# A change to a kernel

A Trainium2 kernel in raw Bass. Each change is traced through the code before it is run; then its result is given, and at the end why.

## The inputs

From the reference program:

~~~python
D_MODEL = 1024
BATCH = 1
SEQ = 256
DEPTH = 2
N_MIXERS = 3
GRID_W = 64
Q_BLOCK = 128
EPS = 1e-6
D_FF = 2816
FFN_RES = 0.5
DIFF_HEAD_DIM = 64
DIFF_HEADS = D_MODEL // (2 * DIFF_HEAD_DIM)
ROPE_THETA = 500000.0
ROPE_DIMS = DIFF_HEAD_DIM // 4
NA_HEAD_DIM = 64
NA_HEADS = D_MODEL // NA_HEAD_DIM
NA_WIN_H = 8
NA_WIN_W = 16
GQA_HEAD_DIM = 64
GQA_Q_HEADS = D_MODEL // GQA_HEAD_DIM
GQA_KV_HEADS = GQA_Q_HEADS // 4
AXIAL_THETA = 10000.0
N_A = len(range(0, DEPTH, N_MIXERS))
N_B = len(range(1, DEPTH, N_MIXERS))
N_C = len(range(2, DEPTH, N_MIXERS))
DEPTH_2 = 1
HEAD_DIM = 64
N_MOBA_HEADS = 8
N_FOX_HEADS = 8
MOBA_WIDTH = N_MOBA_HEADS * HEAD_DIM
FOX_WIDTH = N_FOX_HEADS * HEAD_DIM
MOBA_BLOCK = 256
MOBA_TOPK = 3
Q_CHUNK = 128
ROPE_DIM = HEAD_DIM // 4
D_FF_2 = 11 * D_MODEL // 4
CONV_WIDTH = 3
NORM_EPS = 1e-6
N_BRANCH = 2
NEG_INF = -1e30
IN_SPLITS = (MOBA_WIDTH, MOBA_WIDTH, MOBA_WIDTH, FOX_WIDTH, FOX_WIDTH, FOX_WIDTH, N_FOX_HEADS, N_BRANCH * D_MODEL)
def setup_inputs(seed=0):
    out = dict(first_inputs(seed))
    for name, value in second_inputs(seed + 1).items():
        if name != "x":
            out[name + "_2"] = value
    return out
def setup_inputs(seed=0):
    import zlib
    import numpy as np
    out = dict(_drawn_inputs(seed))
    spreads = {}
    factors = {'attn_norm_g_2': 8.0,
     'b_forget_2': 8.0,
     'b_gate_2': 5.538,
     'moba_q_norm_g_2': 8.0,
     'moba_k_norm_g_2': 8.0,
     'fox_q_norm_g_2': 8.0,
     'fox_k_norm_g_2': 8.0,
     'ffn_norm_g_2': 6.829,
     'ffn_conv_b_2': 8.0}
    for name, (base, spread) in spreads.items():
        noise = np.random.default_rng([zlib.crc32(name.encode()), seed]).standard_normal(out[name].shape)
        drawn = base * np.exp(spread * noise) if base else spread * noise
        out[name] = __import__('jax').numpy.asarray(drawn.astype(out[name].dtype))
    for name, factor in factors.items():
        out[name] = (out[name] * factor).astype(out[name].dtype)
    return out
~~~

## The kernel

This version passes the check below. Parts that the changes do not touch are left out, as marked.

~~~python
from contextlib import ExitStack
import concourse.bass as bass
from concourse import mybir
F32 = mybir.dt.float32
F32R = mybir.dt.float32r
ALU = mybir.AluOpType
ACT = mybir.ActivationFunctionType
AX_X = mybir.AxisListType.X
P = 128
S = 256
NT = S // P
D = 1024
KT = D // P
# ... lines 14 to 17 left out
RING = 6
DMA2 = 32
UP = KT // 2
# ... lines 21 to 23 left out
GW = 64
GR = S // GW
NAH = 16
MASKED = -1e30
TAPS = 3
NAP = 16
SPLIT = (0, 1, 3, 4, 5, 7, 8, 11)
XB = [sum(8 if q in SPLIT or q == 6 else 4 for q in range(r)) for r in range(12)]
# ... lines 32 to 34 left out
C_ID, C_ROPE, C_CAUS, C_TRI, C_HEAD, C_END = 0, 128, 192, 320, 832, 840
C_WIN, C_ALL = C_END, C_END + 512
B_ATTN, B_FFN, B_SUB, B_CONV, B_END = 0, 8, 16, 17, 17 + 4 * 22
def build(nc, x, norm_g, ffn1_wg, ffn1_wu, ffn1_wd, ffn2_wg, ffn2_wu, ffn2_wd, diff_w_in, diff_w_out,
# ... lines 39 to 43 left out
    with ctx:
        def sb(name, shape, dt=F32):
# ... lines 46 to 59 left out
        kT = sb("kT", [P, KT, S])
# ... lines 61 to 84 left out
        nmx = sb("nmx", [P, 2, 2])
# ... lines 86 to 98 left out
        ident = cst[:, C_ID:C_ID + P]
# ... lines 100 to 111 left out
        nab = aux[:, 0:4096].rearrange("p (a w k) -> p a w k", a=8, w=4)
        win = aux[:, 4096:4608].rearrange("p (w k) -> p w k", w=4)
        vwin = aux[:, 4096:8192].rearrange("p (w c) -> p w c", w=4)
        qB = qo[:].rearrange("p (a w k) -> p a w k", a=8, w=4)
        qblk = aux[:, 4096:6144].rearrange("p (t c) -> p t c", t=NT)
        exw = ex[:].rearrange("p b c (q k) -> p (b c) q k", q=2)
        aTw = aT[:].rearrange("p b (d q) k -> p b d q k", d=2)[:, :, 0]
# ... lines 119 to 126 left out
        ps = ctx.enter_context(nc.psum_tensor("ps", [P, 8, 512], F32))
        Y, Z = 0, 4
# ... lines 129 to 147 left out
        s_xl = sem("xt_lo")
# ... lines 149 to 158 left out
        s_qv = sem("chunk_evac_dve")
# ... lines 160 to 165 left out
        s_sc = sem("scores_done")
        s_mx = sem("max_done")
# ... lines 168 to 170 left out
        s_ate = sem("probsT_ready")
# ... lines 172 to 220 left out
        def bank(b, t=0, w=2):
# ... lines 222 to 231 left out
        def hi(act, n0, it=0):
            if isinstance(it, int) and n0 + RING * it >= N_UNITS:
                return
            s = slot(n0)
            act.wait_ge(s_dma[s], DMA2 * (n0 // RING + 1) + DMA2 * it)
            act.wait_ge(s_used, n0 + 1 + RING * it)
            nc.scalar.copy(whi[:, s], raw[:, s]).then_inc(s_hi, 1)
        def lo(dve, n0, it=0):
            if isinstance(it, int) and n0 + RING * it >= N_UNITS:
                return
            s = slot(n0)
            dve.wait_ge(s_hi, n0 + 1 + RING * it)
            nc.vector.tensor_tensor(wlo[:, s], raw[:, s], whi[:, s].bitcast(F32), ALU.subtract).then_inc(s_lo, 1)
# ... lines 245 to 252 left out
        def rounded_first(pe, r, ins, s):
            pe.wait_ge(s_xh, XB[r] + 1)
# ... lines 255 to 259 left out
            pe.wait_ge(s_xl, XB[r] + 1)
# ... lines 261 to 264 left out
        def rounded_part(pe, n0, r, j, t):
            s, c, o = slot(n0 + j), slice(t * P, (t + 1) * P), ps[:, Y + t]
            pe.wait_ge(s_hi, n0 + j + 1)
            pe.wait_ge(s_xh, XB[r] + 4 * t + j + 1)
# ... lines 269 to 273 left out
        def rest_part(pe, n0, r, j, t):
            s, c, o = slot(n0 + j), slice(t * P, (t + 1) * P), ps[:, Y + t]
            pe.wait_ge(s_xl, XB[r] + 4 * t + j + 1)
# ... lines 277 to 281 left out
        def turn_half(pe, r, t, b):
# ... lines 283 to 286 left out
            if t:
                pe.wait_ge(s_xl, XB[r] + 2 * b + 2)
# ... lines 289 to 375 left out
        def last_rows(pe, n0, acts, base, ready=None):
# ... lines 377 to 415 left out
        def split_dve(dve, r, gain, t, b):
            for k in range(4):
                if k % 2 == 0:
                    dve.wait_ge(s_xh, XB[r] + 4 * t + 2 * b + k // 2 + 1)
                c = slice(t * P, (t + 1) * P)
                ins = nc.vector.scalar_tensor_tensor(
                    out=xlo[:, 4 * b + k, c], in0=turned(t, 4 * b + k), scalar=gain(4 * b + k),
                    in1=xhi[:, 4 * b + k, c].bitcast(F32), op0=ALU.mult, op1=ALU.subtract)
                if k % 2:
                    ins.then_inc(s_xl, 1)
        def out_act(act, r, half, base, step, gain=1.0):
            for t in range(NT):
                act.wait_ge(s_tr, TB[r] + 2 * half + t + 1)
                nc.scalar.activation(xhi[:, UP * half:UP * (half + 1), t * P:(t + 1) * P],
                                     ps[:, base + step * t].rearrange("p (k c) -> p k c", c=P), ACT.Copy,
                                     scale=gain).then_inc(s_xh, 1)
        def out_dve(dve, r, half, base, step, gain=1.0):
            for t in range(NT):
                dve.wait_ge(s_xh, XB[r] + 2 * half + t + 1)
                hi_part = xhi[:, UP * half:UP * (half + 1), t * P:(t + 1) * P].bitcast(F32)
                nc.vector.scalar_tensor_tensor(
                    out=xlo[:, UP * half:UP * (half + 1), t * P:(t + 1) * P],
                    in0=ps[:, base + step * t].rearrange("p (k c) -> p k c", c=P), scalar=gain,
                    in1=hi_part, op0=ALU.mult, op1=ALU.subtract).then_inc(s_xl, 1)
# ... lines 440 to 444 left out
        def pre_act(act, r, t):
            nc.scalar.activation(junk, h[:, t], ACT.Square, accum_out=ssx[:, t:t + 1]).then_inc(s_ssx, 1)
            act.wait_ge(s_ssx, 2 * r + t + 1)
        class Steps:
            def __init__(self, eng, s):
                self.eng, self.s, self.n = eng, s, 0
            def done(self, ins):
                ins.then_inc(self.s, 1)
                self.n += 1
                self.eng.wait_ge(self.s, self.n)
        def rstd(steps, out_, ss, n, factor=1.0):
# ... lines 456 to 470 left out
        def post_act(act, q, yt, last, factor, r, gain, nq):
            for idx in range(4):
# ... lines 473 to 479 left out
                nc.scalar.activation(sqa[:, i * 512:(i + 1) * 512], ps[:, Y + idx], ACT.Square,
                                     scale=D ** -0.5 / factor, accum_out=ssy[:, t, i:i + 1]).then_inc(s_ssy, 1)
            next_act(act, r, gain, nq, last)
        def zero_pool(pool, m, r):
            pool.wait_ge(s_rx, r + 1)
            nc.gpsimd.memset(kT[HD:P], 0.0).then_inc(s_kz, 1)
# ... lines 486 to 500 left out
        def post_dve(dve, steps, q, last, r, gain):
            dve.wait_ge(s_gp, 16 * (q + 1))
            for t in range(NT):
# ... lines 504 to 508 left out
                for i in range(2):
                    nc.vector.scalar_tensor_tensor(out=h[:, t, cols[i]], in0=osb[:, t, cols[i]], scalar=ry[:, t:t + 1],
                                                   in1=h[:, t, cols[i]], op0=ALU.mult, op1=ALU.add).then_inc(s_src, 1)
# ... lines 512 to 528 left out
        def ffn_sp(sp, n0, wg, wu, wd, gain=None, after=None):
# ... lines 530 to 542 left out
        def gate_up(pe, n0, it, units=range(UP)):
            for j in units:
                col_unit(pe, n0 + j, it, j, [Z, Z + 1])
        def ffn_pe_with(pe, f, n0, r, turn, early=False, nr=None, mid=None):
# ... lines 547 to 585 left out
        def ffn_pe(pe, f, n0, r, nr, mid=None):
# ... lines 587 to 597 left out
        def ffn_act(act, f, n0, r):
            b = NCH * f
            LAST = NCH - 1
            def swish(last, base=Z):
                act.wait_ge(s_used, used(last))
                for t in range(NT):
                    nc.scalar.activation(silu[:, t], ps[:, base + t, 0:FC], ACT.Silu, scale=rx[:, t:t + 1]).then_inc(s_si, 1)
            def hidden(c, j):
                if j == 0:
                    act.wait_ge(s_ht, b + c + 1)
                if isinstance(c, int) and c == LAST:
                    nc.scalar.copy(thiB[:, j], ps[:, Z + 2 + j, 0:S]).then_inc(s_hth, 1)
                    return
                rows_used(act, n0, c, j)
                nc.scalar.copy(thi[:, j], ps[:, Z + 2 + j, 0:S] if by_tensor(c) else hT[:, j]).then_inc(s_hth, 1)
# ... lines 613 to 686 left out
        def part_sp(sp, n0, w, cols=(0, 1)):
# ... lines 688 to 691 left out
        def proj_sp(sp, n0, w, cols=(0, 1), late=None):
# ... lines 693 to 701 left out
        def chunk_pe(pe, m, n0, e, units):
            if e >= 2:
                pe.wait_ge(s_qa, 6 * m + e - 1)
                pe.wait_ge(s_qv, 6 * m + e - 1)
            for j in units:
                col_unit(pe, n0 + UP * e + j, 0, j, [chunk_bank(e, t, m) for t in range(NT)])
        def tops_act(act, n0, units=range(UP)):
            for j in units:
                hi(act, n0 + RING + j)
        def tops_dve(dve, n0, units=range(UP)):
            for j in units:
                lo(dve, n0 + RING + j)
        def evac_act(act, m, n0, e, r, order):
# ... lines 715 to 717 left out
            nc.scalar.activation(qkv[:, 0, order[e] * 512:(order[e] + 1) * 512], ps[:, chunk_bank(e, 0, m)], ACT.Copy,
                                 scale=rx[:, 0:1]).then_inc(s_qa, 1)
        def evac_dve(dve, m, n0, e, r, order):
# ... lines 721 to 723 left out
            nc.vector.tensor_scalar(qkv[:, 1, order[e] * 512:(order[e] + 1) * 512], ps[:, chunk_bank(e, 1, m)],
                                    rx[:, 1:2], None, ALU.mult).then_inc(s_qv, 1)
        def part_unit(pe, n0, r, u, half, banks, ii=(0, 1), stop=False):
            pe.wait_ge(s_lo, RING + n0 + u + 1)
            j, s = u % 2, slot(n0 + u)
            pe.wait_ge(s_xl, XB[r] + (2 * j + 2 if r == 6 else 2 * half + 2))
            for i in ii:
                k = UP * half + 2 * j + i
                last = mm3([ps[:, b] for b in banks], xhi[:, k], xlo[:, k], s, i, j == 0 and i == 0, stop and j == 1 and i == 1)
            if ii[-1] == 1:
                last.then_inc(s_used, 1)
        def part_quarter(pe, n0, r, u, at):
            pe.wait_ge(s_lo, RING + n0 + u + 1)
            j, s, i, t = u % 2, slot(n0 + u), at // 2, at % 2
            pe.wait_ge(s_xl, XB[r] + 2 * j + i + 1)
            k, c, o = 2 * j + i, slice(t * P, (t + 1) * P), ps[:, Y + 2 * t]
            nc.tensor.matmul(o, xhi[:, k, c], whi[:, s, i], start=k == 0, stop=False)
            nc.tensor.matmul(o, xhi[:, k, c], wlo[:, s, i], start=False, stop=False)
            last = nc.tensor.matmul(o, xlo[:, k, c], whi[:, s, i], start=False, stop=False)
            if at == 3:
                last.then_inc(s_used, 1)
        def end_rows(pe, n0, r, nr):
            pe.wait_ge(s_xl, XB[r] + (5 if r == 6 else 4))
# ... lines 747 to 753 left out
        NEXW = 6
# ... lines 755 to 771 left out
        def qT_act(act, m):
            for bk in range(4):
                act.wait_ge(s_qt, 6 * m + bk + 1)
                nc.scalar.activation(qT[:, 2 * bk:2 * bk + 2, :].rearrange("p k c -> p (k c)"), ps[:, Y + bk],
                                     ACT.Copy, scale=HD ** -0.5).then_inc(s_qta, 1)
# ... lines 777 to 788 left out
        def attn_pe(pe, m, kind, between):
# ... lines 790 to 793 left out
            else:
                pe.wait_ge(s_qa, 6 * m + 5)
                pe.wait_ge(s_qv, 6 * m + 5)
# ... lines 797 to 812 left out
            def turn(i):
# ... lines 814 to 821 left out
                if i >= 2:
                    pe.wait_ge(s_ate, b + i - 1)
# ... lines 824 to 828 left out
            def pv(i):
                p, t = TASKS[i]
                pe.wait_ge(s_ate, b + i + 1)
                if i == 8:
                    pe.wait_ge(s_qa, 6 * m + 6)
                    pe.wait_ge(s_qv, 6 * m + 6)
# ... lines 835 to 852 left out
        def attn_act(act, m, kind, between):
            b = NTASK * m
            def squares(g):
# ... lines 856 to 859 left out
                for hd in range(4):
                    ins = nc.scalar.activation(sqa[:, t * 512 + hd * P:t * 512 + (hd + 1) * P],
                                               ps[:, pv_bank(half, t), hd * P:(hd + 1) * P], ACT.Square,
                                               accum_out=sso[:, t, 4 * half + hd:4 * half + hd + 1])
                ins.then_inc(s_sq, 1)
            for i in range(NTASK + 2):
                between(i)
                if i >= 2:
# ... lines 868 to 875 left out
                    nc.scalar.copy(dst[:, 0:n, 0:k], src[:, 0:n, 0:k]).then_inc(s_ate, 1)
                if i < NTASK:
                    p, t = TASKS[i]
                    w = keys(kind, t) * P
                    act.wait_ge(s_mx, b + i + 1)
# ... lines 881 to 883 left out
                    for c in range(2):
                        nc.scalar.activation(ex[:, i % NEX, c, 0:w], src[:, c, 0:w], ACT.Exp,
                                             bias=nmx[:, i % 2, c:c + 1],
                                             accum_out=rs[:, t, 2 * p + c:2 * p + c + 1]).then_inc(s_ex, 1)
# ... lines 888 to 891 left out
        def attn_dve(dve, steps, m, kind, between):
# ... lines 893 to 918 left out
            for i in range(NTASK + 1):
                between(i)
                if i in (6, 7) and kind == "b2":
# ... lines 922 to 924 left out
                    nc.vector.tensor_tensor((xhi, xlo)[i - 6][:, UP:KT], cB.unsqueeze(1).broadcast_to([P, 4, S]),
                                            head_row[:, heads].unsqueeze(2).broadcast_to([P, 4, S]), ALU.mult).then_inc(s_fr, 1)
                if i < NTASK:
# ... lines 928 to 930 left out
                    if kind == "b2":
                        own = ps[:, Z + i % 2].rearrange("p (c k) -> p c k", c=2)[:, :, t * P:(t + 1) * P]
                        steps.done(nc.vector.tensor_tensor(own, own, caus.unsqueeze(1).broadcast_to([P, 2, P]), ALU.add))
# ... lines 934 to 936 left out
                    nc.vector.tensor_reduce(nmx[:, i % 2], sc, AX_X, ALU.max, negate=True).then_inc(s_mx, 1)
                if i >= 1 and kind == "diff":
# ... lines 939 to 941 left out
                    steps.done(nc.vector.reciprocal(wgt[:, 0:1], rs[:, t, 2 * p + 1:2 * p + 2]))
                    steps.done(nc.vector.tensor_scalar(wgt[:, 1:2], rs[:, t, 2 * p:2 * p + 1], wgt[:, 0:1], lam[:, 4:5],
                                                       ALU.mult, ALU.mult))
                    nc.vector.scalar_tensor_tensor(out=ex[:, j % NEX, 0], in0=ex[:, j % NEX, 1], scalar=wgt[:, 1:2],
                                                   in1=ex[:, j % NEX, 0], op0=ALU.mult, op1=ALU.add).then_inc(s_a, 1)
# ... lines 947 to 952 left out
            between(NTASK + 1)
# ... lines 954 to 961 left out
        def q_turn_dve(dve, j):
            t, c = j // 2, slice((j % 2) * 512, (j % 2 + 1) * 512)
            if j == 0:
                dve.wait_ge(s_nar, NAP)
                dve.wait_ge(s_qa, 6 + 2)
                dve.wait_ge(s_qv, 6 + 2)
            nc.vector.transpose(qblk[:, t, c], qkv[:, t, c]).then_inc(s_qb, 1)
        def q_move_pool(pool):
            pool.wait_ge(s_kz, 4)
            for t in range(NT):
                pool.wait_ge(s_qb, 2 * t + 2)
                for i in range(4):
                    for q in range(4):
                        c0 = (q // 2) * HD + (2 * t + i // 2) * 16
                        ins = nc.gpsimd.tensor_copy(
                            qB[32 * q:32 * q + 32, :, 2 * (i % 2):2 * (i % 2) + 2, c0:c0 + 16],
# ... lines 978 to 980 left out
        def by_column(rows, bk):
            return (kT[rows, 2 * bk:2 * bk + 2, :].rearrange("p a (c g) -> p a g c", g=GR),
                    ps[rows, Y + bk].rearrange("p (a g c) -> p a g c", a=2, g=GR))
        def na_k_act(act):
            for bk in range(4):
                act.wait_ge(s_qt, 8 + bk + 1)
                nc.scalar.activation(*by_column(slice(HD, P), bk), ACT.Copy, scale=HD ** -0.5).then_inc(s_kta, 1)
# ... lines 988 to 990 left out
                nc.vector.tensor_scalar(*by_column(slice(0, HD), bk), HD ** -0.5, None, ALU.mult).then_inc(s_ktv, 1)
        def na_values(eng, half, tile):
            eng.wait_ge(s_qtd, 1)
            eng.wait_ge(s_qa, 6 + 5 + half)
            eng.wait_ge(s_qv, 6 + 5 + half)
            c = slice(half * 512, (half + 1) * 512)
            for w in (2 * tile, 2 * tile + 1):
# ... lines 998 to 1008 stand in the diff
                    pe.wait_ge(s_mx, b + i - 1)
                if i % 4 == 0:
                    pe.wait_ge(s_ktv, 4 + p // 2 + 1)
# ... lines 1012 to 1018 stand in the diff
                if i == 0:
                    pe.wait_ge(s_ktv, 8)
                    pe.wait_ge(s_kta, 8)
                pe.wait_ge(s_a, b + i + 1)
                if i >= 2:
                    pe.wait_ge(s_ate, b + i - 1)
                for q in range(2):
                    ins = nc.tensor.transpose(ps[:, Y + 1 + 2 * (i % 2), q * P:(q + 1) * P], exw[:, i % NEXW, q], ident)
                ins.then_inc(s_at, 1)
            def pv(i):
                p, t = TASKS[i]
# ... lines 1030 to 1040 stand in the diff
                if i < NTASK:
                    scores(i)
                between(i)
                if 3 <= i < NTASK + 3:
                    turn(i - 3)
                if i >= 4:
# ... lines 1047 to 1053 stand in the diff
            act.wait_ge(s_pv, NTASK + 2 * p + 2)
            if p == 0:
                act.wait_ge(s_used, used(n0 + 23))
            for hh in range(2):
                rows, o = head_rows(hh, p)
                ins = nc.scalar.copy(token_rows(xhi, rows, p), o)
            ins.then_inc(s_xh, 1)
        def na_out_dve(dve, p):
            dve.wait_ge(s_xh, XB[6] + p + 1)
            for hh in range(2):
                rows, o = head_rows(hh, p)
                ins = nc.vector.tensor_tensor(token_rows(xlo, rows, p), o, token_rows(xhi, rows, p).bitcast(F32), ALU.subtract)
            ins.then_inc(s_xl, 1)
# ... lines 1067 to 1073 stand in the diff
                    if j >= 2:
                        act.wait_ge(s_pv, b + j - 1)
                    nc.scalar.copy(aTw[:, j % 2], ps[:, Y + 1 + 2 * (j % 2), 0:2 * P].rearrange("p (q k) -> p q k", q=2)).then_inc(s_ate, 1)
                if i < NTASK:
# ... lines 1078 to 1102 stand in the diff
                    dve.wait_ge(s_ex, 2 * (b + j + 1))
# ... lines 1104 to 1109 stand in the diff
            between(NTASK + 1)
            na_out_dve(dve, 6)
            na_out_dve(dve, 7)
        def rope_dve(dve, steps, c0, groups):
            tmp = [qT[:, 0:4, :].rearrange("p k c -> p (k c)")[:, 0:groups * 16].rearrange("p (g c) -> p g c", c=16),
                   qT[:, 4:8, :].rearrange("p k c -> p (k c)")[:, 0:groups * 16].rearrange("p (g c) -> p g c", c=16)]
            for t in range(NT):
                v = qkv[:, t, c0:c0 + groups * HD].rearrange("p (g c) -> p g c", c=HD)
# ... lines 1118 to 1120 left out
                steps.done(nc.vector.tensor_tensor(tmp[0], v[:, :, 0:16], cos, ALU.mult))
                steps.done(nc.vector.tensor_tensor(tmp[1][:, :, 0:8], v[:, :, 8:16], nsin, ALU.mult))
                steps.done(nc.vector.tensor_tensor(tmp[1][:, :, 8:16], v[:, :, 0:8], psin, ALU.mult))
                last = nc.vector.tensor_tensor(v[:, :, 0:16], tmp[0], tmp[1], ALU.add)
                if t == 0:
                    steps.done(last)
            last.then_inc(s_qr, 1)
        def add_dve(dve, yt, last, mid=None):
            for idx in range(4):
# ... lines 1130 to 1133 left out
                nc.vector.tensor_tensor(h[:, idx // 2, c], h[:, idx // 2, c], ps[:, Y + idx], ALU.add).then_inc(s_src, 1)
        def conv_ffn_pe(pe):
            n0 = n["f4"]
            def turn(c):
# ... lines 1138 to 1140 left out
                for g in range(2):
                    for j in range(2):
                        for t in range(NT):
                            ins = nc.tensor.transpose(ps[:, Z + 2 + g, j * S + t * P:j * S + (t + 1) * P],
                                                      ug[:, t, g * FC + j * P:g * FC + (j + 1) * P], ident)
                ins.then_inc(s_ut, 1)
            ffn_pe_with(pe, 4, n0, 11, turn, early=True)
        def conv_ffn_act(act):
            n0 = n["f4"]
            def copy_up(last, base=Z):
                act.wait_ge(s_used, used(last))
                for t in range(NT):
                    nc.scalar.activation(ug[:, t], ps[:, base + t], ACT.Copy, scale=rx[:, t:t + 1]).then_inc(s_ug, 1)
            def move_blocks(c):
                act.wait_ge(s_ub[1], c)
                for i in range(1, 4):
                    for q in range(4):
                        ins = nc.scalar.copy(up_to(1, q, i), up_blocks(1, q, i))
# ... lines 1159 to 1161 left out
            def conv(c):
# ... lines 1163 to 1167 left out
                for j in range(2):
                    nc.scalar.activation(cv0[:, j], gate_rows(c, j), ACT.Identity,
                                         scale=cw[:, 2, j:j + 1], bias=cw[:, 3, j:j + 1]).then_inc(s_c0, 1)
# ... lines 1171 to 1173 left out
            def hidden(c, j):
                act.wait_ge(s_cc, 2 * c + j + 1)
                rows_used(act, n0, c, j)
                nc.scalar.copy(thi[:, j], cv2[:, j]).then_inc(s_hth, 1)
# ... lines 1178 to 1215 left out
        def conv_ffn_dve(dve, steps):
            b, n0 = NCH * 4, n["f4"]
            taps = gB[:, B_CONV:B_END].rearrange("p (k f) -> p k f", k=TAPS + 1)
            def conv(c):
# ... lines 1220 to 1222 left out
                for j in range(2):
                    nc.vector.scalar_tensor_tensor(out=cv0[:, j, 1:S], in0=gate_rows(c, j)[:, 0:S - 1],
                                                   scalar=cw[:, 1, j:j + 1], in1=cv0[:, j, 1:S],
                                                   op0=ALU.mult, op1=ALU.add).then_inc(s_t1, 1)
                for j in range(2):
                    dve.wait_ge(s_t1, 2 * c + 1 + j)
                    nc.vector.scalar_tensor_tensor(out=cv0[:, j, 2:S], in0=gate_rows(c, j)[:, 0:S - 2],
                                                   scalar=cw[:, 0, j:j + 1], in1=cv0[:, j, 2:S],
                                                   op0=ALU.mult, op1=ALU.add).then_inc(s_c1, 1)
# ... lines 1232 to 1287 left out
        def _(sp):
            sp.dma_start(cst[:, 0:P], const_pack[:, 0:P]).then_inc(s_cst, 16)
            sp.dma_start(h[:, 0, 0:512], x[0, 0:P, 0:512]).then_inc(s_x[0], 16)
            def load_x(j):
                if j == 0:
                    sp.dma_start(h[:, 0, 512:D], x[0, 0:P, 512:D]).then_inc(s_x[1], 16)
                if j == 1:
                    sp.dma_start(h[:, 1], x[0, P:S, :]).then_inc(s_x[2], 16)
# ... lines 1296 to 1318 left out
        def _(pool):
# ... lines 1320 to 1329 left out
            nc.gpsimd.memset(pad, MASKED).then_inc(s_pad, 1)
            pool.wait_ge(s_pad, 1)
            for r in range(GR):
                src = bass.AP(na_rpb.tensor, (7 - r) * 31, [[15 * 31, NAH], [31, GR], [1, 31]])
                pool.dma_start(pad[r::GR, :, 48:79], src).then_inc(s_rp, 16)
            pool.wait_ge(s_rp, 16 * GR)
# ... lines 1336 to 1340 left out
            for i in range(64):
# ... lines 1342 to 1345 left out
                pool.dma_start(nab[cc::16, :, w], src).then_inc(s_nab, 16)
# ... lines 1347 to 1362 left out
            for i in range(NAP):
                pool.wait_ge(s_used, used(n["f1"] + 3 * i))
                v = nab[:, i // 2, 2 * (i % 2):2 * (i % 2) + 2]
                nc.gpsimd.tensor_tensor(v, v, win[:, 2 * (i % 2):2 * (i % 2) + 2], ALU.add).then_inc(s_nar, 1)
# ... lines 1367 to 1371 left out
            nc.gpsimd.memset(qB[0:HD, :, :, HD:P], 0.0).then_inc(s_kz, 1)
            nc.gpsimd.memset(qB[HD:P, :, :, 0:HD], 0.0).then_inc(s_kz, 1)
# ... lines 1374 to 1394 left out
        def _(act):
            rows = norm_g.rearrange("i j (k c) -> (i j k) c", c=P)
            act.dma_start(rowsA[0:KT], rows[0:KT]).then_inc(s_rows, 16)
            act.dma_start(rowsA[KT:], rows[KT:]).then_inc(s_rowsA, 16)
            act.wait_ge(s_gT, 1)
            nc.scalar.copy(gA[:, 0:KT], ps[:, Y + 2, 0:KT]).then_inc(s_gev, 1)
# ... lines 1401 to 1410 left out
            nc.scalar.copy(gA[:, KT:], ps[:, Y + 2, KT:96])
            nc.scalar.copy(gB[:], ps[:, Y + 2, P:P + B_END]).then_inc(s_gev, 1)
# ... lines 1413 to 1416 left out
                pre_act(act, 0, t)
            hi(act, 5)
            ffn_act(act, 0, n["f0"], 0)
            post_act(act, 0, 1, n["f0"] + 65, 0.5, 1, gainA(0, 2), 1)
            def na_qkv_act(n0, r):
                for e in range(4):
                    tops_act(act, n0 + UP * e)
# ... lines 1424 to 1439 stand in the diff
                    tops_act(act, n0 + UP * e)
                    evac_act(act, m, n0, e, r, IN_ORDER)
                if m == 0:
                    act.wait_ge(s_scr, 16)
                qT_act(act, m)
                kT_act(act, m)
                tops_act(act, n0 + UP * 5, range(1))
                def between(i):
                    if i == 10:
                        evac_act(act, m, n0, 5, r, IN_ORDER)
                    if i in (2, 6, 10):
                        hi(act, n0 + UP * 5 + RING + 1 + i // 4)
                    if i == 16:
                        act.wait_ge(s_sub, 1)
                        out_act(act, 2, 0, Y, 2, gain_sub)
                return between
            act.wait_ge(s_lsum, 1)
            nc.scalar.activation(lam[:, 2:4], lam[:, 0:2], ACT.Exp).then_inc(s_lexp, 1)
# ... lines 1458 to 1469 left out
            for j in range(2, 5):
                hi(act, n["out1"] + RING + j)
            post_act(act, 4, 5, n["out1"] + 7, 1.0, 7, gainA(1, 4), 5)
# ... lines 1473 to 1476 left out
            nc.scalar.copy(wfx[:, :, 0:8], wf[:]).then_inc(s_wfh, 1)
            for e in range(4):
                tops_act(act, n0 + UP * e)
                evac_act(act, 2, n0, e, 6, B2_ORDER)
            act.wait_ge(s_qa, 16)
            act.wait_ge(s_qv, 16)
# ... lines 1483 to 1487 left out
            tops_act(act, n0 + UP * 4)
            evac_act(act, 2, n0, 4, 6, B2_ORDER)
            tops_act(act, n0 + UP * 5)
            evac_act(act, 2, n0, 5, 6, B2_ORDER)
            act.wait_ge(s_fv, 2)
            nc.scalar.activation(lf[:, 1], lf[:, 1], ACT.Exp, scale=-1.0).then_inc(s_fe, 1)
            act.wait_ge(s_fe, 1)
            nc.scalar.activation(lf[:, 1], lf[:, 1], ACT.Ln, bias=1.0).then_inc(s_fe, 1)
            tops_act(act, ng)
            act.wait_ge(s_fc, 1)
            nc.scalar.copy(cH, ps[:, Y, 0:S]).then_inc(s_fh, 1)
            tops_act(act, ng + UP)
            qT_act(act, 2)
            tops_act(act, ng + 2 * UP, range(2))
            kT_act(act, 2)
            tops_act(act, ng + 2 * UP, range(2, UP))
            tops_act(act, ng + 3 * UP, range(1))
# ... lines 1505 to 1536 left out
        def _(dve):
# ... lines 1538 to 1540 left out
            lo(dve, 0)
            split_dve(dve, 0, gainA(0, 0), 0, 0)
            lo(dve, 1)
            split_dve(dve, 0, gainA(0, 0), 0, 1)
            split_dve(dve, 0, gainA(0, 0), 1, 0)
            lo(dve, 2)
            split_dve(dve, 0, gainA(0, 0), 1, 1)
            lo(dve, 3)
            for i in range(4, RING):
                lo(dve, i)
            dve.wait_ge(s_gev, 2)
            dve.wait_ge(s_rx, 1)
            ffn_dve(dve, 0, n["f0"])
            post_dve(dve, steps, 0, n["f0"] + 65, 1, gainA(0, 2))
            def na_qkv_dve(n0, r):
                for e in range(4):
                    for j in range(UP):
                        tops_dve(dve, n0 + UP * e, range(j, j + 1))
                        if e == 2:
                            q_turn_dve(dve, j)
# ... lines 1561 to 1575 stand in the diff
                for e in range(4):
                    tops_dve(dve, n0 + UP * e)
                    evac_dve(dve, m, n0, e, r, IN_ORDER)
                if rotate:
                    dve.wait_ge(s_qa, 6 * m + 4)
                    dve.wait_ge(s_qv, 6 * m + 4)
                    dve.wait_ge(s_scr, 16)
                    rope_dve(dve, steps, 0, 32)
                tops_dve(dve, n0 + UP * 4)
                evac_dve(dve, m, n0, 4, r, IN_ORDER)
                kT_dve(dve, m)
                tops_dve(dve, n0 + UP * 5, range(1))
                def between(i):
                    if i == 10:
                        evac_dve(dve, m, n0, 5, r, IN_ORDER)
                    if i in (3, 7, 11):
                        lo(dve, n0 + UP * 5 + RING + (i + 1) // 4)
                    if i == 17:
                        out_dve(dve, 2, 0, Y, 2, gain_sub)
                return between
            dve.wait_ge(s_lam, 16)
            steps.done(nc.vector.tensor_tensor(lamp[:], lamv[:].rearrange("p (a b) c -> p a b c", b=2)[:, :, 0],
                                               lamv[:].rearrange("p (a b) c -> p a b c", b=2)[:, :, 1], ALU.mult))
            nc.vector.tensor_reduce(lam[:, 0:2], lamp[:], AX_X, ALU.add).then_inc(s_lsum, 1)
            dve.wait_ge(s_lexp, 1)
            steps.done(nc.vector.tensor_tensor(lam[:, 5:6], lam[:, 3:4], lam[:, 2:3], ALU.subtract))
            steps.done(nc.vector.tensor_scalar(lam[:, 4:5], lam[:, 5:6], -LAM_INIT, None, ALU.add))
# ... lines 1603 to 1607 left out
            lo(dve, n["out0"] + RING)
            out_dve(dve, 2, 1, Z, 1, gain_sub)
            for j in range(1, 5):
                lo(dve, n["out0"] + RING + j)
# ... lines 1612 to 1618 left out
            between = na_qkv_dve(n["qkv1"], 4)
            dve.wait_ge(s_nar, NAP)
            na_dve(dve, steps, between)
            for j in range(2, 5):
                lo(dve, n["out1"] + RING + j)
            post_dve(dve, steps, 4, n["out1"] + 7, 7, gainA(1, 4))
# ... lines 1625 to 1630 left out
            for e in range(4):
                tops_dve(dve, n0 + UP * e)
                evac_dve(dve, 2, n0, e, 6, B2_ORDER)
            def head_scale(t):
                dve.wait_ge(s_ro, 4 + t + 1)
                for half in range(2):
                    v = qkv[:, t, half * 1536:half * 1536 + D].rearrange("p (g c) -> p g c", c=HD)
                    steps.done(nc.vector.tensor_tensor(
# ... lines 1639 to 1643 left out
            def gate_logits(c):
                dve.wait_ge(s_used, used(ng + UP * c + 3))
                for t in range(NT):
                    nc.vector.scalar_tensor_tensor(out=gates[:, t, c * 512:(c + 1) * 512],
                                                   in0=ps[:, Z + 2 * (c % 2) + t], scalar=rx[:, t:t + 1],
                                                   in1=bgate[:, c * 512:(c + 1) * 512], op0=ALU.mult,
                                                   op1=ALU.add).then_inc(s_g, 1)
            for k in range(4):
                dve.wait_ge(s_sq, 4 + k + 1)
                nc.vector.tensor_reduce(sso[:, k // 2, (k % 2) * 16:(k % 2 + 1) * 16],
                                        sq4[k].rearrange("p (g c) -> p g c", c=HD), AX_X, ALU.add).then_inc(s_ss, 1)
# ... lines 1655 to 1668 left out
            nc.vector.scalar_tensor_tensor(out=lf[:, 1], in0=lf[:, 2], scalar=-2.0, in1=lf[:, 0],
                                           op0=ALU.mult, op1=ALU.add).then_inc(s_fv, 1)
# ... lines 1671 to 1684 left out
            nc.vector.tensor_tensor(cB[96:128], cH[96:128].bitcast(F32), ps[96:128, Y, 0:S], ALU.subtract).then_inc(s_fcv, 1)
# ... lines 1686 to 1700 left out
            def merged(half):
                for t in range(NT):
# ... lines 1703 to 1708 left out
                    nc.vector.tensor_tensor(osb[:, t, c], osb[:, t, c], sqa[:, t * 512:(t + 1) * 512], ALU.add).then_inc(s_src, 1)
# ... lines 1710 to 1721 left out
            lo(dve, nb + 4)
            out_dve(dve, 10, 0, Y, 2)
            lo(dve, nb + 5)
            merged(1)
            lo(dve, nb + 6)
            out_dve(dve, 10, 1, Z + 2, 1)
            lo(dve, nb + 7)
            for j in range(5):
                lo(dve, n["out2"] + RING + j)
            def first_tile():
                lo(dve, n["out2"] + RING + 5)
# ... lines 1733 to 1737 left out
        def _(pe):
# ... lines 1739 to 1742 left out
            nc.tensor.transpose(ps[:, Y + 2, 0:KT], rowsA[0:KT], ident[0:KT, 0:KT]).then_inc(s_gT, 1)
            def turn_rows():
                pe.wait_ge(s_rowsB, 80)
                pe.wait_ge(s_rowsA, 16)
                nc.tensor.transpose(ps[:, Y + 2, 0:96], rowsA, ident[0:96, 0:96])
                nc.tensor.transpose(ps[:, Y + 2, P:P + B_END], rowsB, ident[0:B_END, 0:B_END]).then_inc(s_gT, 1)
# ... lines 1749 to 1752 left out
            def qkv_pe(m, n0, r, kind):
# ... lines 1754 to 1759 left out
                pe.wait_ge(s_qv, 6 * m + 4)
# ... lines 1761 to 1764 left out
                def between(i):
                    if i == 1:
                        chunk_pe(pe, m, n0, 5, range(1, 2))
                    if i in (3, 5, 7, 9):
                        last_chunk_half(pe, n0 + UP * 5 + (i + 1) // 4 + 1, (i + 1) // 4 + 1, (i - 3) // 2 % 2, Z + 2, Z + 3)
                    if i == 15:
                        turn_out(pe, 2, o_sb, 0, Y, 2)
                    if i == 18:
                        part_unit(pe, no, 2, 0, 0, (Y, Y + 2))
                return between
            def na_qkv_pe(n0, r):
# ... lines 1776 to 1778 left out
                chunk_pe(pe, 1, n0, 3, range(UP))
                chunk_pe(pe, 1, n0, 4, range(2))
                pe.wait_ge(s_qa, 6 + 4)
                pe.wait_ge(s_qv, 6 + 4)
                qk_turn(pe, 1, "na", 1)
                chunk_pe(pe, 1, n0, 4, range(2, UP))
                pe.wait_ge(s_qtd, 1)
                pe.wait_ge(s_kta, 4 + 3)
                pe.wait_ge(s_ktv, 4 + 3)
                chunk_pe(pe, 1, n0, 5, range(1))
                def between(i):
# ... lines 1790 to 1800 stand in the diff
                pe.wait_ge(s_lo, RING + n0 + 1)
                last = mm3([ps[:, b0], ps[:, b1]], xhi[:, 2 * j + i], xlo[:, 2 * j + i], s, i, False, j == UP - 1 and i == 1)
                if i == 1:
                    last.then_inc(s_used, 1)
            attn_pe(pe, 0, "diff", qkv_pe(0, n["qkv0"], 1, "diff"))
            part_unit(pe, n["out0"], 2, 1, 0, (Y, Y + 2))
            part_unit(pe, n["out0"], 2, 2, 0, (Y + 1, Y + 3))
            turn_out(pe, 2, o_sb, 1, Z, 1)
            part_unit(pe, n["out0"], 2, 3, 0, (Y + 1, Y + 3))
            end_rows(pe, n["out0"], 2, 3)
# ... lines 1811 to 1817 stand in the diff
            n0, ng = n["qkv2"], n["gates"]
            def gate_pe(c, units):
                if c < 2:
                    pe.wait_ge(s_qa, 17 + c)
                    pe.wait_ge(s_qv, 17 + c)
                else:
                    pe.wait_ge(s_g, 2 * (c - 1))
# ... lines 1825 to 1843 left out
            for t in range(NT):
                ins = nc.tensor.matmul(ps[:, Y, 0:S], lf4[:, t], tri[:, t], start=t == 0, stop=t == NT - 1)
# ... lines 1846 to 1854 left out
            def between_pe(i):
# ... lines 1856 to 1859 left out
                if i in (16, 17):
                    part_unit(pe, n["bra"], 9, 0, 0, (Y, Y + 2), (i - 16,))
                if i == 18:
                    part_unit(pe, n["bra"], 9, 1, 0, (Y, Y + 2), stop=True)
            attn_pe(pe, 2, "b2", between_pe)
            part_unit(pe, n["bra"], 9, 2, 0, (Y + 1, Y + 3))
            turn_out(pe, 9, o_sb, 1, Z, 1)
            part_unit(pe, n["bra"], 9, 3, 0, (Y + 1, Y + 3), stop=True)
            for u in range(2):
                part_unit(pe, n["brb"], 9, u, 1, (Z + 2, Z + 3), stop=True)
            part_unit(pe, n["brb"], 9, 2, 1, (Z, Z + 1))
            turn_out(pe, 10, osb, 0, Y, 2)
            part_unit(pe, n["brb"], 9, 3, 1, (Z, Z + 1), stop=True)
            for u in range(2):
                part_unit(pe, n["out2"], 10, u, 0, (Y + 1, Y + 3))
            turn_out(pe, 10, osb, 1, Z + 2, 1)
            for u in range(2, 4):
                part_unit(pe, n["out2"], 10, u, 0, (Y, Y + 2))
# ... lines 1878 to 1920 left out
    for i, (shape, dtype) in enumerate(_OUTS):
# ... lines 1922 to 1927 left out
~~~

## The check

Each version is built for the chip and then run in the instruction-level simulator with its race detector on. The run must end, and the outputs must be finite and agree with the reference within bounds. A version can fail by a data race, a semaphore race, a deadlock, NaN or inf, wrong values, a read of memory that it has not written, or a refusal by the build. The simulator fills memory that was never written with NaN and refuses most reads of bytes that still belong to an earlier tile.

## Change 1, to the kernel above

~~~diff
--- before.py
+++ after.py
@@ -998,11 +998,12 @@
                 for r in range(GR):
                     p0 = (r % 2) * GW + NW[w] // 4
                     eng.dma_start(vwin[r::GR, w, c], qkv[p0:p0 + 32, r // 2, 2 * D + c.start:2 * D + c.stop]).then_inc(s_vw[2 * half + tile], 16)
+        def na_scores(i):
+            return ps[:, Z, (i % 2) * S:(i % 2 + 1) * S]
         def na_pe(pe, between):
             b = NTASK
             pe.wait_ge(s_kz, 4)
             pe.wait_ge(s_qa, 6 + 5)
-            pe.wait_ge(s_qv, 6 + 5)
             def scores(i):
                 p, t = TASKS[i]
                 if i >= 2:
@@ -1012,7 +1013,7 @@
                     pe.wait_ge(s_kta, 4 + p // 2 + 1)
                 for q in range(2):
                     k0 = NW[2 * t + q]
-                    ins = nc.tensor.matmul(ps[:, Z + i % 2, q * P:(q + 1) * P], qB[:, p, 2 * t + q], kT[:, p, k0:k0 + P],
+                    ins = nc.tensor.matmul(na_scores(i)[:, q * P:(q + 1) * P], qB[:, p, 2 * t + q], kT[:, p, k0:k0 + P],
                                            start=True, stop=True)
                 ins.then_inc(s_sc, 1)
             def turn(i):
@@ -1030,11 +1031,13 @@
                 pe.wait_ge(s_ate, b + i + 1)
                 if i % 8 < 2:
                     pe.wait_ge(s_vw[i // 8 * 2 + i % 8], 16 * 8)
-                if t == 0 and p >= 2:
-                    pe.wait_ge(s_xl, XB[6] + p - 1)
+                if i == 0:
+                    pe.wait_ge(s_qv, 6 + 5)
+                if t == 0 and p >= 3:
+                    pe.wait_ge(s_xl, XB[6] + p - 2)
                 for q in range(2):
                     w = 2 * t + q
-                    ins = nc.tensor.matmul(ps[:, Z + 2 + p % 2, w * P:(w + 1) * P], vwin[:, w, p * P:(p + 1) * P], aTw[:, i % 2, q],
+                    ins = nc.tensor.matmul(ps[:, Z + 1 + p % 3, w * P:(w + 1) * P], vwin[:, w, p * P:(p + 1) * P], aTw[:, i % 2, q],
                                            start=True, stop=True)
                 ins.then_inc(s_pv, 1)
             for i in range(NTASK + 4):
@@ -1047,7 +1050,7 @@
                     pv(i - 4)
         def head_rows(hh, p):
             rows = slice(hh * HD, (hh + 1) * HD)
-            return rows, ps[rows, Z + 2 + p % 2].rearrange("p (b h g c) -> p b h g c", b=4, h=2, g=GR)[:, :, hh]
+            return rows, ps[rows, Z + 1 + p % 3].rearrange("p (b h g c) -> p b h g c", b=4, h=2, g=GR)[:, :, hh]
         def token_rows(x, rows, p):
             return x[rows, p, :].rearrange("p (g b c) -> p b g c", g=GR, b=4)
         def na_out_act(act, n0, p):
@@ -1067,7 +1070,6 @@
         def na_act(act, n0, between):
             b = NTASK
             for i in range(NTASK + 3):
-                between(i)
                 if i >= 3:
                     j = i - 3
                     act.wait_ge(s_at, b + j + 1)
@@ -1078,25 +1080,27 @@
                     p, t = TASKS[i]
                     act.wait_ge(s_mx, b + i + 1)
                     for q in range(2):
-                        nc.scalar.activation(exw[:, i % NEXW, q], exw[:, i % NEXW, q], ACT.Exp, bias=nmx[:, i % 2, q:q + 1],
+                        nc.scalar.activation(exw[:, i % NEXW, q], exw[:, i % NEXW, q], ACT.Exp, scale=-1.0, bias=nmx[:, i % 2, q:q + 1],
                                              accum_out=rs[:, t, 2 * p + q:2 * p + q + 1]).then_inc(s_ex, 1)
+                between(i)
                 if i >= 6 and i % 2 == 0:
                     na_out_act(act, n0, (i - 6) // 2)
             na_out_act(act, n0, 7)
         def na_dve(dve, steps, between):
             b = NTASK
             for i in range(NTASK + 1):
-                between(i)
                 if i < NTASK:
                     p, t = TASKS[i]
                     dve.wait_ge(s_sc, b + i + 1)
                     if i >= NEXW:
                         dve.wait_ge(s_at, b + i - NEXW + 1)
-                    steps.done(nc.vector.tensor_tensor(exw[:, i % NEXW], ps[:, Z + i % 2, 0:2 * P].rearrange("p (q k) -> p q k", q=2),
-                                                       nab[:, p, 2 * t:2 * t + 2], ALU.add))
                     if i >= 2:
                         dve.wait_ge(s_ex, 2 * (b + i - 1))
-                    nc.vector.tensor_reduce(nmx[:, i % 2], exw[:, i % NEXW], AX_X, ALU.max, negate=True).then_inc(s_mx, 1)
+                    for q in range(2):
+                        ins = nc.vector.tensor_tensor_reduce(
+                            out=exw[:, i % NEXW, q], in0=na_scores(i)[:, q * P:(q + 1) * P], in1=nab[:, p, 2 * t + q],
+                            scale=-1.0, scalar=-MASKED, op0=ALU.add, op1=ALU.min, accum_out=nmx[:, i % 2, q:q + 1])
+                    ins.then_inc(s_mx, 1)
                 if i >= 1:
                     j = i - 1
                     p, t = TASKS[j]
@@ -1104,6 +1108,7 @@
                     steps.done(nc.vector.reciprocal(ri[:, t, 2 * p:2 * p + 2], rs[:, t, 2 * p:2 * p + 2]))
                     nc.vector.tensor_tensor(exw[:, j % NEXW], exw[:, j % NEXW],
                                             ri[:, t, 2 * p:2 * p + 2].unsqueeze(2).broadcast_to([P, 2, P]), ALU.mult).then_inc(s_a, 1)
+                between(i)
                 if i >= 7 and i % 2 == 1:
                     na_out_dve(dve, (i - 7) // 2)
             na_out_dve(dve, 5)
@@ -1424,16 +1429,16 @@
                     evac_act(act, 1, n0, e, r, IN_ORDER)
                 tops_act(act, n0 + UP * 4, range(2))
                 na_k_act(act)
-                tops_act(act, n0 + UP * 4, range(2, UP))
+                tops_act(act, n0 + UP * 4, range(2, 3))
                 evac_act(act, 1, n0, 4, r, IN_ORDER)
-                hi(act, n0 + UP * 5 + RING)
+                tops_act(act, n0 + UP * 4, range(3, UP))
                 def between(i):
-                    if i == 8:
+                    if i == 7:
                         evac_act(act, 1, n0, 5, r, IN_ORDER)
-                    if i in (2, 4, 7):
-                        hi(act, n0 + UP * 5 + RING + (2, 4, 7).index(i) + 1)
-                    if i in (14, 18):
-                        hi(act, n["out1"] + RING + i // 18)
+                    if i in (1, 3, 5, 9):
+                        hi(act, n0 + UP * 5 + RING + i // 2 - i // 9)
+                    if i in (13, 17):
+                        hi(act, n["out1"] + RING + i // 17)
                 return between
             def qkv_act(m, n0, r):
                 for e in range(5):
@@ -1561,15 +1566,15 @@
                     evac_dve(dve, 1, n0, e, r, IN_ORDER)
                 tops_dve(dve, n0 + UP * 4, range(2))
                 na_k_dve(dve)
-                tops_dve(dve, n0 + UP * 4, range(2, UP))
+                tops_dve(dve, n0 + UP * 4, range(2, 3))
                 evac_dve(dve, 1, n0, 4, r, IN_ORDER)
-                lo(dve, n0 + UP * 5 + RING)
+                tops_dve(dve, n0 + UP * 4, range(3, UP))
                 def between(i):
-                    if i == 8:
+                    if i == 7:
                         evac_dve(dve, 1, n0, 5, r, IN_ORDER)
-                    if i in (3, 5, 8):
-                        lo(dve, n0 + UP * 5 + RING + (3, 5, 8).index(i) + 1)
-                    if i in (15, 17):
+                    if i in (2, 4, 6, 10):
+                        lo(dve, n0 + UP * 5 + RING + i // 2 - 1 - i // 10)
+                    if i in (14, 17):
                         lo(dve, n["out1"] + RING + i // 17)
                 return between
             def qkv_dve(m, n0, r, rotate):
@@ -1790,11 +1795,13 @@
                     if i in (0, 1, 2, 3, 5, 6):
                         at = i + 2 - i // 5
                         last_chunk_half(pe, n0 + UP * 5 + at // 2, at // 2, at % 2, Y, Y + 2)
-                    if i == 10:
+                    if i == 9:
                         pe.wait_ge(s_qa, 12)
                         pe.wait_ge(s_qv, 12)
-                    if 10 <= i < 18:
-                        part_quarter(pe, n0 + 24, 6, (i - 10) // 4, (i - 10) % 4)
+                    if 9 <= i < 17:
+                        part_quarter(pe, n0 + 24, 6, (i - 9) // 4, (i - 9) % 4)
+                    if i in (17, 18):
+                        part_unit(pe, n0 + 24, 6, 2, 0, (Y + 1, Y + 3), (i - 17,))
                 return between
             def last_chunk_half(pe, n0, j, i, b0, b1):
                 s = slot(n0)
@@ -1811,7 +1818,6 @@
             ffn_pe(pe, 1, n["f1"], 3, 4)
             ffn_pe(pe, 2, n["f2"], 4, 5)
             na_pe(pe, na_qkv_pe(n["qkv1"], 5))
-            part_unit(pe, n["out1"], 6, 2, 0, (Y + 1, Y + 3))
             part_unit(pe, n["out1"], 6, 3, 0, (Y + 1, Y + 3))
             end_rows(pe, n["out1"], 6, 7)
             ffn_pe(pe, 3, n["f3"], 7, 8)
~~~

### Trace

1. Hunks in order.
- `na_scores(i)` is new: bank Z, columns 0:256 or 256:512 by parity. It replaces banks Z and Z+1. `wait_ge(s_qv, 6 + 5)` leaves the head of `na_pe`.
- The score matmuls write `na_scores(i)`.
- `pv` moves from banks Z+2+p%2 to Z+1+p%3. Its `s_xl` wait goes from `p - 1` at p>=2 to `p - 2` at p>=3, and the `s_qv` wait reappears at i == 0. `head_rows` follows the banks.
- `na_act`: `between(i)` moves behind the Exp, which gains `scale=-1.0`.
- `na_dve`: add plus max-reduce become two `tensor_tensor_reduce` into `exw` and `nmx`, the second incrementing `s_mx`. The `s_ex` wait comes earlier, and `between` later.
- ACT and DVE schedules: evac 4 comes after three tops, evac 5 at 7, and the hi/lo trips shift.
- PE `between`: `part_quarter` at 9..16, `part_unit` u=2 at 17 and 18 on (Y+1, Y+3). The `part_unit` u=2 after `na_pe` is removed.

2. Arithmetic of the fused op. It stores -(score+bias), folding with min from `-MASKED` = 1e30, so `nmx` = -(max). Exp with scale -1 gives exp(score+bias-max). A masked entry becomes about +1e30 or more, and Exp of about -1e30 or less is 0. There is one PSUM input and one SBUF input, which VectorE allows. The values are right.

3. Hazards of `exw` and `nmx`. Task i writes slot i%6 after `s_at` b+i-5, which means the transpose of task i-6 is done. `nmx[:, i%2]` is rewritten after `s_ex` 2(b+i-1), so both Exps of task i-2 are done. That wait now stands before the write, as it must. ACT waits `s_mx` b+i+1, which is raised only by the second half. VectorE is strict FIFO, so both halves are behind it.

4. `pv` bank reuse. p=3 returns to bank Z+1, last used by p=0. The wait at p=3 is `s_xl` XB[6]+1, raised by `na_out_dve(0)`, and that op itself waited for ACT's copy. p=7 uses Z+2 after p=4 and waits XB[6]+5. The period of three matches the distance.

5. Moved `s_qv` wait. Scores touch only bank Z, and `pv(0)`, the first writer of Z+1, waits for `s_qv` 11. `chunk_bank` is left out, so whether DVE's half of chunk 4 lives in Z+1 is not visible. The edit fits that placement but does not prove it.

6. Ring trips. ACT i=1,3,5,9 gives offsets 0,1,2,3 (9//2-1=3). DVE i=2,4,6,10 gives 0,1,2,3 (10//2-1-1=3). The out1 units come at 13 and 17 on ACT, and at 14 and 17 on DVE, the latter through `between(NTASK + 1)`. PE finishes chunk-5 units 1, 2 and 3 at i=1, 3 and 6, before the hi that needs each one. No circular wait shows.

7. `part_quarter` at i=9 waits `s_xl` XB[6]+1. That comes from DVE trip 7, after ACT trip 6, after `pv(1)` at PE trip 5. At i=15 it needs XB[6]+4, from DVE trip 13. These waits are met.

8. Scores share a bank. PE issues `scores(1)` with no `s_mx` wait (`if i >= 2`), while DVE after `s_sc` b+1 reads `na_scores(0)`. Mid-loop, `scores(8)` waits `s_mx` b+7, meaning tasks 0..6 are reduced, while DVE may be reading task 7. Do other waits close it? `turn(4)` in the previous trip waits `s_a` b+5, and `pv(3)` waits `s_ate` b+4. Both are older tasks. So PE writes columns 0:256 of bank Z while DVE reads columns 256:512 of the same bank, on all quadrants. The Trainium skill's PSUM page says this pair collides even at disjoint columns, and that guarding must go by bank × quadrant. Before the change the parity put the two in different banks. Nothing orders them now.

9. `part_unit` inside the loop. There are 16 tasks (p 0..7, t 0..1), and the loop runs i=0..19. In each trip the order is `scores(i)`, `between(i)`, `turn(i - 3)`, `pv(i - 4)`. At i=17, `between` calls `part_unit(pe, n0 + 24, 6, 2, 0, (Y + 1, Y + 3), (0,))`, whose j=0, i=0 is the start of the accumulation. Who else uses those banks? `turn` writes `ps[:, Y + 1 + 2 * (i % 2), ...]`: turn(13) at trip 16 goes to Y+3, turn(14) at trip 17 to Y+1, and turn(15) at trip 18 to Y+3.

10. Is the copy of turn(13) out of Y+3 finished before trip 17 writes Y+3? ACT reads it with `nc.scalar.copy(aTw[:, j % 2], ps[:, Y + 1 + 2 * (j % 2), 0:2 * P]...)`, raising `s_ate` to b+14. The last `s_ate` wait on PE before that point is `pv(12)` at trip 16, for b+13. `part_unit` waits only for `s_lo` of unit 2 and for `s_xl` XB[6]+2 (j=0), and the latter is met by DVE trip 9. Neither covers b+14. So the PE write to columns 0:256 of Y+3 and ACT's read of the same bytes are unordered. This is a true byte overlap, apart from any bank rule.

11. The same placement also destroys data. After the trip-17 matmuls put the k=0 product in Y+1 and Y+3, turn(14) overwrites Y+1[0:256] and turn(15) overwrites Y+3[0:256]. Later parts then add onto transposed probabilities or replace them. The out1 result would be wrong in chunk 1 even with lucky timing. In the old code this unit stood after `na_pe`, behind every turn and `pv(15)`'s `s_ate` wait.

12. Weighing. The bank-Z overlap of step 8 is met first in time. The Y+3 overlap of step 10 is a plain read/write race on equal bytes, with no semaphore between. Step 11 would only show if the race detector stayed silent. No deadlock or illegal operand appears in the printed lines. The forecast is a failure by data race.

Verdict before the run: it fails with a data race (chance of passing: 3 in 100).

### Result

The version failed with a data race.

~~~text
PsumBankConflict: PSUM bank conflict (core 0): DVE READ(ps) and the earlier PE WRITE(ps) both use PSUM bank 4, partitions 0-31, and nothing orders them: the earlier instruction is PE instruction #3296 and engine DVE is only synchronized with PE instructions through #3288.
Prior Instruction I-7287 :  PE Matmult out=[dt.float32@ps_set+2432:[[4096, 128], [1, 128]]] in=[dt.float32@kT_set+128:[[2048, 128], [1, 128]], dt.float32@qo_set+384:[[4096, 128], [1, 128]]] start_tensor_calc=True stop_tensor_calc=True tile_size=(128, 128) tile_position=(0, 0)  update:S[scores_done]++1
Current Instruction I-4048 : DVE TENSOR_TENSOR_REDUCE_ADD_MIN wait:S[scores_done]>=17 out=[dt.float32@ex_set:[[1536, 128], [1, 128]], dt.float32@nmx_set:[[4, 128], [1, 1]]] in=[dt.float32@ps_set+2048:[[4096, 128], [1, 128]], dt.float32@aux_set:[[8192, 128], [1, 128]], 1000000000000000000000000000000, -1] isa_opcode=174 verify=True op_name=TENSOR_TENSOR_REDUCE_ADD_MIN rd1_en=True subdim=0 shape=CustomDveShape.TTSS imm2=0.0 row=1 perf_max=0 stateful=False 
~~~

## Trying a fix

Step 8 found it: PE #3296 is the last matmul of `scores(1)`, and DVE, synchronized through #3288, reads task 0 in bank 4. `scores(i)` needs `s_mx` at b + i. Steps 10 and 11 found the next fault: `part_unit` u=2 must follow the last turn and its copy.

~~~diff
--- before.py
+++ after.py
@@ -1007,6 +1007,6 @@
             def scores(i):
                 p, t = TASKS[i]
-                if i >= 2:
-                    pe.wait_ge(s_mx, b + i - 1)
+                if i >= 1:
+                    pe.wait_ge(s_mx, b + i)
                 if i % 4 == 0:
                     pe.wait_ge(s_ktv, 4 + p // 2 + 1)
@@ -1801,6 +1801,7 @@
                     if 9 <= i < 17:
                         part_quarter(pe, n0 + 24, 6, (i - 9) // 4, (i - 9) % 4)
-                    if i in (17, 18):
-                        part_unit(pe, n0 + 24, 6, 2, 0, (Y + 1, Y + 3), (i - 17,))
+                    if i == NTASK + 3:
+                        pe.wait_ge(s_ate, 2 * NTASK)
+                        part_unit(pe, n0 + 24, 6, 2, 0, (Y + 1, Y + 3))
                 return between
             def last_chunk_half(pe, n0, j, i, b0, b1):
~~~

`scores(i)` now starts after both halves of task i - 1 are read; that reduction needs only earlier trips of PE and ACT, so no circle appears. At trip 19 all turns are issued and `s_ate` 32 covers their copies, so nothing overwrites unit 2's sums. The remaining risk is the moved `s_qv` wait with the left-out `chunk_bank`, and the left-out lines of `end_rows`. Both look likely to be sound. Chance of passing: 85 in 100.

The patched version passed the check.

The run confirms the patched version in the simulator; it was not run on a chip. The patch cures both faults and keeps the shared bank and the fused op. It gives up the overlap of `scores(i)` with DVE's reduction of task i - 1, and moves unit 2 from trips 17 and 18 to 19. No run tested either hunk alone. The remarks on `chunk_bank` and `end_rows` were guesses at left-out lines.

## Why change 1 failed

The Trainium skill's PSUM page asks for a guard by bank × quadrant, not by address. Before the change, parity put neighbouring tasks in Z and Z+1, so a wait reaching back two tasks was enough.

A chip would be harmed where the accesses overlap in time: that page measures a TensorE write against a VectorE read at disjoint columns as `PSUM_COLLISION`, status 1004, with mostly wrong data read.

The second fault has its own rule: nothing else may write the elements of a sum until it is read, and while the sum is open no TensorE instruction may clear the written-bits of its bank and quadrants. The sum's first write must follow the last read of the old data there. Before the change, unit 2 stood after `na_pe`, which gave both.

The trace in hindsight. The verdict was right. Step 8 decided it: the missing wait and the shared bank are what the message reports. 

The second fault, steps 9 to 11, was not reached, because the run stopped at the first conflict. The passing run of the patched version does not show it separately, since both places were mended together; it rests on the order of the printed lines.

Step 5 rests on the left-out `chunk_bank`. The patched version keeps the moved `s_qv` wait and passed, which supports that placement without showing the left-out lines. It also ran to its end, so no circular wait showed there, even with the stricter `s_mx` wait.

To carry over. When a change packs two PSUM buffers that alternate by parity into column halves of one bank, recheck each wait that allows the next write during the previous read. On trn2 the guard must cover bank × quadrant, so disjoint columns do not help.
